# A change to a kernel

A Trainium2 kernel in Tile. Each change is traced through the code before it is run; then its result is given, and at the end why.

## The inputs

From the reference program:

~~~python
D_MODEL = 1024
BATCH = 1
SEQ = 256
DEPTH = 2
F32 = jnp.float32
GRID_W = 64
CTX_LEN = 256
N_BRANCH = 4
MIX_W = 512
HEAD_DIM = 64
RMS_EPS = 1e-6
HY_BANDS = 16
HY_EMB = 1 + 2 * HY_BANDS
HY_FFN = 64
HY_DECAY_TARGET = 1e-2
HY_SHORT_PCT = 0.3
HY_LONG_PCT = 1.5
RW_HEADS = MIX_W // HEAD_DIM
RW_DECAY_RANK = 64
RW_A_RANK = 64
RW_G_RANK = 128
RW_DECAY_SCALE = 0.606531
RW_GN_EPS = 64e-5
RW_SPLITS = (MIX_W, MIX_W, MIX_W, RW_DECAY_RANK, RW_DECAY_RANK, RW_A_RANK, RW_A_RANK, RW_G_RANK)
RW_IN = sum(RW_SPLITS)
S5_GROUP = 16
S5_GROUPS = MIX_W // S5_GROUP
S5_STATE = 64
S5_DT_MIN = 1e-3
S5_DT_MAX = 1e-1
GLA_HEADS = 4
GLA_DK = MIX_W // 2
GLA_DV = MIX_W
GLA_HK = GLA_DK // GLA_HEADS
GLA_HV = GLA_DV // GLA_HEADS
GLA_GATE_RANK = 16
GLA_GATE_NORM = 16.0
GLA_CHUNK = 64
GLA_SPLITS = (GLA_DK, GLA_DK, GLA_DV, GLA_DV, GLA_GATE_RANK, GLA_GATE_RANK)
GLA_IN = sum(GLA_SPLITS)
D_FF = 2816
N_EXPERTS = 8
TOP_K = 2
D_FF_EXPERT = 3584
MOE_BLOCK = 128
N_MOE = DEPTH // 2
~~~

The reference program's inputs, by name, type and shape:

~~~text
x: float32 [1, 256, 1024]
c: float32 [1, 1024]
ctx: float32 [1, 256, 1024]
c_ctx: float32 [1024]
ada_w: float32 [2, 1024, 6144]
ada_b: float32 [2, 6144]
norm_mix_g: float32 [2, 1024]
norm_ffn_g: float32 [2, 1024]
w_in: float32 [2, 1024, 9632]
hy_conv_w: float32 [2, 3, 1536]
hy_conv_b: float32 [2, 1536]
hy_f_w1: float32 [2, 33, 64]
hy_f_b1: float32 [2, 64]
hy_f_w2: float32 [2, 64, 64]
hy_f_b2: float32 [2, 64]
hy_f_w3: float32 [2, 64, 1024]
hy_f_b3: float32 [2, 1024]
hy_bias: float32 [2, 512]
rw_mu: float32 [2, 2, 1920]
rw_w0: float32 [2, 2, 512]
rw_w_up: float32 [2, 2, 64, 512]
rw_a0: float32 [2, 2, 512]
rw_a_up: float32 [2, 2, 64, 512]
rw_g_up: float32 [2, 128, 512]
rw_k_k: float32 [2, 512]
rw_k_a: float32 [2, 512]
rw_r_k: float32 [2, 8, 64]
rw_ln_g: float32 [2, 512]
rw_ln_b: float32 [2, 512]
s5_a_re: float32 [2, 2, 32, 64]
s5_a_im: float32 [2, 2, 32, 64]
s5_log_dt: float32 [2, 2, 32]
s5_b_re: float32 [2, 32, 64, 16]
s5_b_im: float32 [2, 32, 64, 16]
s5_c_re: float32 [2, 32, 16, 64]
s5_c_im: float32 [2, 32, 16, 64]
s5_d: float32 [2, 512]
s5_glu_w: float32 [2, 512, 512]
s5_glu_b: float32 [2, 512]
gla_gate_up: float32 [2, 2, 16, 256]
gla_gate_b: float32 [2, 2, 256]
gla_norm_g: float32 [2, 128]
w_branch: float32 [2, 4, 512, 1024]
w_out: float32 [2, 1024, 1024]
ffn_w1: float32 [1, 1024, 2816]
ffn_w3: float32 [1, 1024, 2816]
ffn_w2: float32 [1, 2816, 1024]
moe_router_w: float32 [1, 1024, 8]
moe_router_b: float32 [1, 8]
moe_w1: float32 [1, 8, 1024, 3584]
moe_w3: float32 [1, 8, 1024, 3584]
moe_w2: float32 [1, 8, 3584, 1024]
final_norm_g: float32 [1024]
~~~

## The kernel

This version passes the check below. Parts that the changes do not touch are left out, as marked.

~~~python
import math
from contextlib import ExitStack
import numpy as np
import concourse.bass as bass
import concourse.tile as tile
from concourse import mybir
F32 = mybir.dt.float32
FR = mybir.dt.float32r
I32 = mybir.dt.int32
U32 = mybir.dt.uint32
AF = mybir.ActivationFunctionType
OP = mybir.AluOpType
# ... lines 13 to 15 left out
NL = 2
T = 256
# ... lines 18 to 184 left out
def host_consts():
# ... lines 186 to 197 left out
    bd = np.zeros((128, 128), f)
    bd[:64, :64] = 1
    bd[64:, 64:] = 1
# ... lines 201 to 205 left out
    sl, tl = s2 % 64, t2 % 64
    crf = ((sl <= tl).astype(f) - (sl <= 31).astype(f)) * same / 16
    cuf = (sl <= tl) * same / 16
    crb = ((sl >= tl).astype(f) - (sl >= 32).astype(f)) * same / 16
    cub = (sl >= tl) * same / 16
    lcf = (sl > tl) * same / 16
    lcb = (sl < tl) * same / 16
    c["glac"] = np.concatenate([crf, cuf, crb, cub, lcf, lcb, (sl <= tl) * same, (sl >= tl) * same],
# ... lines 214 to 239 left out
    c["rwc"] = np.concatenate([mf, mb, bd, rst, np.concatenate([J, J], axis=0), lo16, 1 - lo16], axis=1)
    return c
RWC = {"mf": (0, 128), "mb": (128, 128), "bd": (256, 128), "rst": (384, TT), "J": (384 + TT, 64), "lo": (448 + TT, 1), "hi": (449 + TT, 1)}
# ... lines 243 to 247 left out
NB = (dict(ar=3, bkt=3, B_=2, fv=3, sr=3), dict(ar=3, bkt=3, B_=3, fv=3, sr=3))
SB = ({}, dict(ph=2, sc=2, BT=2))
class Trunk:
# ... lines 251 to 255 left out
        self.PS = ctx.enter_context(tc.tile_pool(name="psum", bufs=1, space=PSUM))
        self.banks(mm=(0, 1, 2), mx=(3, 4, 5, 6, 7))
# ... lines 258 to 285 left out
    def ps(self, name):
        r = self.rings[name]
        b = r[0][r[1] % len(r[0])]
        r[1] += 1
        return self.PS.tile([128, 512], F32, name=f"bank{b}", tag=f"bank{b}", bufs=1)
    def mm_ps(self):
        return self.ps("mm")
    def mx_ps(self):
        return self.ps("mx")
    def mm(self, out, lhsT, rhs, start=True, stop=True):
        return self.nc.tensor.matmul(out, lhsT, rhs, start=start, stop=stop, skip_group_check=True)
    def wsplit(self, src, cols=1024, pool=None, hi="a", lo="p", bufs=None):
        pool = pool or self.W
        out = []
        for o in range(0, cols, 512):
# ... lines 301 to 305 left out
            self.split(w[:, 0:n], wh[:, 0:n], wl[:, 0:n], hi, lo)
# ... lines 307 to 310 left out
    def split(self, x, xh, xl, hi="a", lo="p"):
        nc = self.nc
        if hi == "a":
            nc.scalar.activation(xh, x, AF.Copy)
# ... lines 315 to 319 left out
        self.mm(out, wh, xh, start=start, stop=False)
        self.mm(out, wh, xl, start=False, stop=False)
        self.mm(out, wl, xh, start=False, stop=stop)
# ... lines 323 to 327 left out
    def ada(self, l, r, pool, ring="mx", nb=5):
# ... lines 329 to 337 left out
        pp = self.ps(ring)
# ... lines 339 to 351 left out
        mps = self.ps(ring)
# ... lines 353 to 370 left out
    def norm(self, h, g, sc, sh, out, s0=0, lo=None, pool=None):
        nc = self.nc
        with ExitStack() as es:
            pl = es.enter_context(self.tc.tile_pool(name="normp", bufs=1))
            ts = slice(s0 * T, TT)
            ss = self.mx_ps()
# ... lines 377 to 383 left out
            bc = self.mx_ps()
            for t in range(2 * s0, 4):
                self.mm(bc[:, t * 128:t * 128 + 128], rs[:, t:t + 1].to_broadcast([128, 128]), self.ident)
# ... lines 387 to 394 left out
            nc.vector.scalar_tensor_tensor(am, sc, 1.0, g[:, :, None].to_broadcast([128, 8, 2]), op0=OP.add,
                                           op1=OP.mult)
            for k in range(8):
                for s in range(s0, 2):
                    sl = slice(s * T, s * T + T)
                    b = sh[:, k, s:s + 1]
                    if lo is None:
                        x = out[:, k]
                        nc.vector.scalar_tensor_tensor(x, h[s][:, k], am[:, k, s:s + 1], bc[:, sl], op0=OP.mult,
# ... lines 404 to 407 left out
                    nc.vector.scalar_tensor_tensor(x, h[s][:, k], am[:, k, s:s + 1], bc[:, sl], op0=OP.mult,
                                                   op1=OP.mult)
                    nc.scalar.activation(out[:, k, sl], x, AF.Identity, bias=b)
                    nc.vector.scalar_tensor_tensor(lo[:, k, sl], x, b, out[:, k, sl].bitcast(F32), op0=OP.add,
# ... lines 412 to 418 left out
    def shift(self, p, ts, ct, out):
        nc = self.nc
        s0 = ts.start // T
        pv = p.rearrange("p (s t) -> p s t", s=2)[:, s0:ts.stop // T, :]
        ov = out.rearrange("p (s t) -> p s t", t=T)
        mu0, mu1 = self.v("rw_mu", ct), self.v("rw_mu", 15 + ct)
        nc.scalar.activation(ov, pv, AF.Copy, scale=self.rwm[:, ct:ct + 1])
        nc.vector.scalar_tensor_tensor(ov[:, :, 1:T], pv[:, :, 0:T - 1], mu0, ov[:, :, 1:T], op0=OP.mult, op1=OP.add)
        nc.vector.scalar_tensor_tensor(ov[:, :, 0:T - 1], pv[:, :, 1:T], mu1, ov[:, :, 0:T - 1], op0=OP.mult,
                                       op1=OP.add)
    def rwkv(self, l, dst, yo):
        nc, A, tc = self.nc, self.A, self.tc
        last = l == NL - 1
        full = slice(0, TT)
        ots = slice(T, TT) if last else full
        c0 = 2 if last else 0
        cc = range(c0, 4)
        q0, nq = 2 * c0, 8 - 2 * c0
        no = TT - ots.start
        V_, G_ = nc.vector, nc.gpsimd
        self.banks(mm=(0, 1), mx=(2, 3), bx=(4, 5, 6), po=(7,))
        with ExitStack() as es:
# ... lines 441 to 463 left out
            Wt = R.tile([128, 16, 128], F32, name="Wz")
            G_.memset(Wt, 0.0)
            bd = self.rc("bd")
            def pre(i):
# ... lines 468 to 481 left out
                p = self.mx_ps()
                self.mm(p, bd, t_)
# ... lines 484 to 490 left out
            for i in range(4):
                up, kt, vt, rt, nkk = nxt
                ks = R.tile([128, no], F32, name="ksum")
                U = R.tile([128, 2, 8, 2, 64], F32, name="U")
                SG, AR, BKT, BB, FV, PT = [], [], [], [], [], []
                self.phase(f"rw{l}.{i}.up")
                dec = [self.mm_ps() for _ in range(2)]
                rat = [self.ps("bx") for _ in range(2)]
                for z, (pz, x) in enumerate(((dec, twd), (rat, sad))):
                    for d in range(2):
                        self.mm(pz[d], up[64 * d:64 * d + 64, z], x[64 * d:64 * d + 64, :])
                for d in range(2):
# ... lines 503 to 507 left out
                    way = slice(None, None, 1 - 2 * d)
# ... lines 509 to 511 left out
                    if d == 0:
                        G_.memset(PP[:, :, 0:1], 1.0)
                        Pc, Pv, Pt = PP[:, :, 1:65], PP[:, :, 0:64], cv[:, :, 63]
                    else:
                        G_.memset(PP[:, :, 64:65], 1.0)
# ... lines 517 to 527 left out
                    if d == 0:
                        G_.tensor_copy(ks, kd[:, ots])
                    else:
                        G_.tensor_add(ks, ks, kd[:, ots])
# ... lines 532 to 542 left out
                    if q0:
                        G_.tensor_mul(alr[:, 0:q0], ck[:, 0:q0], rv(Pv)[:, 0:q0])
                    al2 = alr[:, q0:].rearrange("p (c z b) t -> p c z b t", z=2, b=2)
                    ar = al2[:, :, 1]
                    two = (lambda x: x.rearrange("p (c b) t -> p c b t", b=2))
                    G_.tensor_mul(al2[:, :, 0], two(ck[:, q0:]), two(rv(Pv)[:, q0:]))
                    V_.tensor_mul(ar, two(rt.rearrange("p (c t) -> p c t", t=64)), two(Pc[:, q0:8]))
                    bkt = R.tile([128, 8, 128], F32, name="bkt", bufs=NB[l]["bkt"])
                    for q in range(2):
                        pt = self.mx_ps()
# ... lines 553 to 556 left out
                        nc.scalar.activation(bkt[:, 4 * q:4 * q + 4, :], pt, AF.Copy)
                    B_ = R.tile([128, 8, 128], F32, name="B_", bufs=NB[l]["B_"])
                    pt = self.mx_ps()
                    for c2 in range(4):
                        nc.tensor.transpose(pt[:, c2 * 128:c2 * 128 + 128], al2[:, c2 - c0, 0] if c2 >= c0 else alr[:, 2 * c2:2 * c2 + 2], self.ident)
                    nc.scalar.activation(B_[:, :, 0:64], pt.rearrange("p (s k) -> p s k", s=8), AF.Copy)
                    fv = R.tile([128, 8, 2, 64], F32, name="fv", bufs=NB[l]["fv"])
                    pt = self.mx_ps()
                    if d == 0:
                        for c2 in range(4):
                            nc.tensor.transpose(pt[:, c2 * 128:c2 * 128 + 128], vt[:, c2 * 128:c2 * 128 + 128],
                                                self.ident)
                        ev, od = 0, 64
                    else:
                        for o in range(2):
                            sl = slice(64 * o, 64 * o + 64)
                            self.mm(pt[sl], self.rc("J")[sl], FV[0][sl, 1 - o:8:2])
                        ev, od = 64, 0
                    ptv = pt.rearrange("p (c h v) -> p c h v", c=4, h=2)
                    nc.scalar.activation(fv[64:128, 0:8:2], ptv[ev:ev + 64], AF.Copy)
                    nc.scalar.activation(fv[0:64, 1:8:2], ptv[od:od + 64], AF.Copy)
                    sr = R.tile([128, nq, 2, 64], F32, name="sr", bufs=NB[l]["sr"])
                    o = 0 if d == 0 else 128
                    mka, mkr = self.rwc[:, o:o + 64], self.rwc[:, o + 64:o + 128]
                    for lo in (0, 2):
                        w = 2 if lo >= c0 else 1
                        pa = [self.mx_ps()[:, 0:256 * w].rearrange("p (c b z t) -> p c b z t", c=2, b=2, z=w)
                              for _ in range(2)]
                        for e in range(2):
                            c2 = lo + e
                            for par in range(2):
                                for h in range(2):
                                    hs = slice(64 * h, 64 * h + 64)
                                    self.mm(pa[h][:, e, par], BK[hs, c2, 2 * par:2 * par + 2, :],
                                            al2[hs, c2 - c0, :, par] if w == 2 else alr[hs, 2 * c2 + par, :])
                        for h in range(2):
                            sl = slice(2 * lo + h, 2 * lo + 4, 2)
                            V_.tensor_mul(U[:, d, sl], pa[h][:, :, :, 0],
                                          mka[:, None, None, :].to_broadcast([128, 2, 2, 64]))
                            if w == 2:
                                V_.tensor_mul(sr[:, 2 * lo + h - q0:2 * lo + 4 - q0:2], pa[h][:, :, :, 1],
                                              mkr[:, None, None, :].to_broadcast([128, 2, 2, 64]))
                    pt = self.mx_ps()
                    ptv = pt.rearrange("p (s v) -> p s v", s=8)
                    for c2 in range(4):
                        for h in range(2):
                            for par in range(2):
                                kr = 64 * (1 - par)
                                self.mm(ptv[64 * par:64 * par + 64, 2 * c2 + h, :],
                                        U[kr:kr + 64, d, 2 * c2 + h, par], fv[kr:kr + 64, 2 * c2 + par, h, :])
                    nc.scalar.activation(B_[:, :, 64:128], ptv, AF.Copy)
                    self.fill(3 if self.early else FQ[l][i][d])
                    SG.append(sr), AR.append(ar), BKT.append(bkt), BB.append(B_), FV.append(fv), PT.append(pt_)
                self.phase(f"rw{l}.{i}.inv")
                bv = R.tile([128, no], F32, name="bv")
                V_.scalar_tensor_tensor(ks, rt, self.v("rw_rk", i), ks, op0=OP.mult, op1=OP.mult)
                p = self.mx_ps()
                self.mm(p[:, ots], bd, ks)
                V_.tensor_mul(bv, p[:, ots], vt[:, ots])
                At = R.tile([128, 1024], F32, name="Ai")
                Xt = R.tile([128, 1024], F32, name="Xi")
                Pt_ = R.tile([128, 1024], F32, name="Pr")
                lo16, hi16 = self.rc("lo"), self.rc("hi")
                Ai = At[:, 0:512].rearrange("p (t s) -> p t s", t=16)
                A16 = At[:, 512:768].rearrange("p (t s) -> p t s", t=16)
                for q in range(4):
                    b = q % 2
                    src = U[32 * q:32 * q + 32, :, :, q // 2, 32 * b:32 * b + 32].rearrange(
# ... lines 625 to 633 stand in the diff
                G_.memset(Xt[:, 0:512], 0.0)
                G_.memset(Xt[:, 0:512:33], 1.0)
                for s in range(15):
                    n, m = 15 - s, s + 1
                    pv = At[:, 768:768 + n * m].rearrange("p (a b) -> p a b", a=n)
                    V_.tensor_mul(pv, A16[:, s + 1:16, s:s + 1].to_broadcast([128, n, m]),
                                  Xi[:, s:s + 1, 0:m].to_broadcast([128, n, m]))
                    V_.tensor_add(Xi[:, s + 1:16, 0:m], Xi[:, s + 1:16, 0:m], pv)
                nc.scalar.activation(X2n, Xi.rearrange("p t s -> p s t")[:, :, None, :].to_broadcast([128, 16, 2, 16]),
                                     AF.Copy)
                V_.tensor_copy(X2[:, :, 1, :], Xi)
                xt = Pt_[:, 0:512].rearrange("p (t e z) -> p t e z", t=16, e=2)
                xn = Pt_[:, 512:1024].rearrange("p (s e z) -> p s e z", s=16, e=2)
                V_.transpose(Pt_[:, 0:512], Xt[:, 0:512])
                V_.transpose(Pt_[:, 512:1024], Xt[:, 512:1024])
                p1, p2 = self.mx_ps(), self.mx_ps()
                V_.memset(p1[:, 0:256], 0.0)
                V_.memset(p2[:, 0:256], 0.0)
                p1v, p2v = [x[:, 0:256].rearrange("p (z t) -> p z t", z=16) for x in (p1, p2)]
                T1 = At[:, 0:256].rearrange("p (z t) -> p z t", z=16)
                for z in range(16):
                    for q in range(4):
                        r16 = slice(32 * q, 32 * q + 16)
                        o = 32 * (q % 2) + 16
                        self.mm(p1v[r16, z], U[r16, z // 8, z % 8, q // 2, o:o + 16], xn[r16, :, 0, z])
                nc.scalar.activation(T1, p1v, AF.Copy)
                for z in range(16):
                    for q in range(4):
                        r16 = slice(32 * q, 32 * q + 16)
                        self.mm(p2v[r16, z], T1[r16, z], xt[r16, :, 1, z])
                for q in range(4):
                    sl = slice(32 * q, 32 * q + 32)
                    wt = Wt[sl, :, sl].rearrange("p z (e t) -> p e t z", e=2)
# ... lines 667 to 672 stand in the diff
                    y = dst()
                self.fill(FQ[l][i][2])
                if i < 3:
                    nxt = pre(i + 1)
                self.phase(f"rw{l}.{i}.fil")
                self.fill(FQ[l][i][5])
                po = self.ps("po")
                EV, GG, ZZ = [], [], []
                self.phase(f"rw{l}.{i}.b0")
                for d in range(2):
                    Ev = R.tile([128, 4, 2, 64], F32, name="Ev", tag="O" if d else "Ev")
                    EV.append(Ev)
                    B_, fv = BB[d], FV[d]
                    for q in range(2):
# ... lines 687 to 709 stand in the diff
                        nc.scalar.activation(fv[0:64, 4 * q:4 * q + 4:2], fvv[0:64], AF.Copy)
                        V_.tensor_copy(fv[64:128, 4 * q + 1:4 * q + 4:2], fvv[64:128])
                for d in range(2):
                    GT = R.tile([128, 8, 128], F32, name="GT", tag=("S1" if d else "S0") if last else "Ai" if d else "Pr")
                    GG.append(GT)
                    Ev, bkt = EV[d], BKT[d]
                    pts = [self.ps("bx") for _ in range(2)]
                    for pt in pts:
# ... lines 718 to 745 stand in the diff
                    pts = [self.ps("bx") for _ in range(2)]
                    for c2 in cc:
                        for h in range(2):
                            for par in range(2):
                                o = 64 * par
                                self.mm(pts[par][64 * h:64 * h + 64, c2 * 64:c2 * 64 + 64],
                                        Ev[o:o + 64, c2, h], sr[o:o + 64, 2 * c2 + h - q0, par, :])
                    for par in range(2):
                        V_.tensor_add(re[:, par:nq:2],
                                      pts[par][:, c0 * 64:256].rearrange("p (c t) -> p c t", t=64),
                                      ar[:, :, par])
                    for c in range(q0, 8):
                        for h in range(2):
                            self.mm(po[64 * h:64 * h + 64, 64 * c:64 * c + 64], fv[:, c, h, :],
                                    sr[:, 2 * (c // 2) + h - q0, c % 2, :], start=(d == 0 and c == q0), stop=False)
# ... lines 761 to 767 stand in the diff
                O = R.tile([128, TT], F32, name="O")
                nc.scalar.activation(O[:, ots], po[:, ots], AF.Copy)
                pm = self.ps("bx")
                self.mm(pm[:, ots], bd, O[:, ots])
                V_.scalar_tensor_tensor(O[:, ots], pm[:, ots], -1.0 / 64, O[:, ots], op0=OP.mult, op1=OP.add)
                sq = R.tile([128, TT], F32, name="gsq", tag="Ev")
                nc.scalar.activation(sq[:, ots], O[:, ots], AF.Square)
                pm = self.ps("bx")
                self.mm(pm[:, ots], bd, sq[:, ots])
                nc.scalar.activation(sq[:, ots], pm[:, ots], AF.Sqrt, bias=self.eps[:, 1:2], scale=1.0 / 64)
                V_.reciprocal(sq[:, ots], sq[:, ots])
                V_.scalar_tensor_tensor(O[:, ots], O[:, ots], self.v("rw_lng", i), sq[:, ots], op0=OP.mult,
                                        op1=OP.mult)
                V_.scalar_tensor_tensor(O[:, ots], O[:, ots], self.v("rw_lnb", i), bv, op0=OP.add, op1=OP.add)
                pg = self.ps("bx")
                self.mm(pg[:, ots], up[:, 2], sgd)
                V_.tensor_mul(y[:, i, ots.start - yo:TT - yo], O[:, ots], pg[:, ots])
        self.banks(mm=(0, 1, 2), mx=(3, 4, 5, 6, 7))
        return y
    def gla(self, l, dst, yo):
        nc, A, tc = self.nc, self.A, self.tc
        last = l == NL - 1
        full, lat = slice(0, TT), slice(T, TT)
        ots = lat if last else full
        t0 = 2 if last else 0
        tts = range(t0, 4)
        nt = 4 - t0
        y = dst()
        with ExitStack() as es:
            R = es.enter_context(tc.tile_pool(name="gl1", bufs=1))
            R2 = es.enter_context(tc.tile_pool(name="gl2", bufs=2))
            cst = R.tile([128, 1024], F32, name="glac")
            nc.scalar.dma_start(cst, A["glac"])
            gup = R.tile([33, 512], F32, name="glaup")
            nc.scalar.dma_start(gup, A["gla_up"][l])
            ngh = R.tile([128, 1], F32, name="glangh")
            nc.vector.tensor_scalar(ngh, self.v("gla_ng"), 0.5, None, op0=OP.mult)
            def perm(x):
                return x[:, lat].rearrange("p (r c) -> p c r", r=4)
            def evac(o, p, scale=1.0, s0=0):
                if s0 == 0:
                    nc.scalar.activation(o[:, 0:T], p[:, 0:T], AF.Copy, scale=scale)
                nc.scalar.activation(o[:, lat].rearrange("p (c r) -> p c r", r=4), perm(p), AF.Copy, scale=scale)
            gdT = R.tile([33, TT], F32, name="gdT")
            p = self.proj(l, "glagd", full, lo="v")
            evac(gdT[0:32], p[0:32])
            nc.gpsimd.memset(gdT[32:33, :], 1.0)
            lg = R.tile([128, 4, 512], F32, name="lg")
            ex = R.tile([128, 4, 512], F32, name="lge")
            for t in range(4):
                p = self.mx_ps()
                self.mm(p, gdT[:, t * 128:t * 128 + 128], gup)
# ... lines 820 to 829 left out
            for i in range(2):
                p = self.proj(l, f"glaq{i}", ots, lo="v")
                evac(qt[:, i], p, 0.125, 1 if last else 0)
            vt = R.tile([128, 4, 512], F32, name="gv")
            for i in range(4):
# ... lines 835 to 837 left out
                p = self.mx_ps()
                for t in range(4):
                    nc.tensor.transpose(p[:, t * 128:t * 128 + 128], vf[:, t * 128:t * 128 + 128], self.ident)
                nc.scalar.activation(vt[:, :, i * 128:i * 128 + 128], p.rearrange("p (t f) -> p t f", t=4), AF.Copy)
            kT = R.tile([128, 4, 2, 128], F32, name="gkT")
            for i in range(2):
                p = self.mx_ps()
                for t in range(4):
                    nc.tensor.transpose(p[:, t * 128:t * 128 + 128], kt[:, i, t * 128:t * 128 + 128], self.ident)
                nc.scalar.activation(kT[:, :, i, :], p.rearrange("p (t d) -> p t d", t=4), AF.Copy)
            kL = R.tile([128, 4, 2, 256], F32, name="gkL")
            for t in range(4):
                p = self.mx_ps()
# ... lines 851 to 854 left out
                nc.vector.tensor_mul(kL[:, t], kL[:, t],
                                     kT[:, t].rearrange("p i f -> p (i f)")[:, None, :].to_broadcast([128, 2, 256]))
# ... lines 857 to 862 left out
            for i in range(2):
                EE, QQ, SS, KK = [], [], [], []
                for d in range(2):
                    E = R2.tile([128, 4, 2, 128], F32, name="gE", bufs=2)
                    En = R2.tile([128, 4, 128], F32, name="gEn", bufs=1)
                    for q in range(2):
                        p = self.mx_ps()
# ... lines 870 to 872 left out
                        pv = p.rearrange("p (t b f) -> p t b f", t=2, b=2)
                        nc.scalar.activation(E[:, 2 * q:2 * q + 2], pv, AF.Exp)
                        nc.scalar.activation(En[:, 2 * q:2 * q + 2], pv[:, :, 0, :], AF.Exp, scale=-1.0)
                    qq = R2.tile([128, 4, 2, 128], F32, name="gqq", bufs=2)
                    kk = R2.tile([128, 4, 128], F32, name="gkk", bufs=2)
                    nc.vector.tensor_mul(qq[:, t0:4], E[:, t0:4],
                                         qt[:, i].rearrange("p (t f) -> p t f", t=4)[:, t0:4, None, :].to_broadcast(
# ... lines 880 to 884 left out
                    for par in range(2):
                        p = self.mx_ps()
                        o = 64 * par
# ... lines 888 to 894 left out
                    for n in range(7):
                        c, cn = order[n], order[n + 1]
                        u = pu[c % 2][:, (c // 2) * 128:(c // 2) * 128 + 128]
                        if n == 0:
                            nc.vector.tensor_copy(S[:, cn], u)
                        else:
                            lastcol = 64 * (c % 2) + (63 if d == 0 else 0)
                            nc.vector.scalar_tensor_tensor(S[:, cn], S[:, c], E[:, c // 2, 1, lastcol:lastcol + 1], u,
                                                           op0=OP.mult, op1=OP.add)
                    QQ.append(qq), SS.append(S), KK.append(kk)
                for h in range(2):
                    o = 64 * h
                    for d in range(2):
                        p = self.mx_ps()
# ... lines 909 to 911 left out
                        nc.vector.copy_predicated(scz[h, d][:, t0:4],
                                                  msk[:, None, :].to_broadcast([128, nt, 128]),
# ... lines 914 to 916 left out
                    po = self.mx_ps()
                    for t in tts:
                        tgt = po[:, t * 128:t * 128 + 128]
                        self.mm(tgt, sc[:, t, :], vt[:, t, (2 * i + h) * 128:(2 * i + h) * 128 + 128], start=True,
                                stop=False)
                        for par in range(2):
                            c = 2 * t + par
                            for d in range(2):
                                if c == (0 if d == 0 else 3):
                                    continue
                                self.mm(tgt[64 * par:64 * par + 64], QQ[d][o:o + 64, t, 1, 64 * par:64 * par + 64],
                                        SS[d][o:o + 64, c, :], start=False, stop=(d == 1))
                    nc.scalar.activation(Ot[:, t0:4, 2 * i + h, :], po.rearrange("p (t f) -> p t f", t=4)[:, t0:4],
                                         AF.Copy)
# ... lines 931 to 943 left out
            nc.vector.tensor_mul(Ot[:, t0:4].rearrange("p t h f -> p (t h) f"),
                                 Ot[:, t0:4].rearrange("p t h f -> p (t h) f"),
                                 st[:, 0:n16][:, :, None].to_broadcast([128, n16, 128]))
            for h in range(4):
                p = self.mx_ps()
                for t in tts:
                    nc.tensor.transpose(p[:, t * 128:t * 128 + 128], Ot[:, t, h, :], self.ident)
                if not last:
# ... lines 952 to 979 left out
    def s5(self, l, y, yo):
        nc, A, tc = self.nc, self.A, self.tc
        last = l == NL - 1
        cw = 32 if last else 64
        cl = 64 - cw
        ots = slice(T, TT) if last else slice(0, TT)
        V_, G_ = nc.vector, nc.gpsimd
        with ExitStack() as es:
# ... lines 988 to 991 left out
            par = R.tile([128, 3, 32], F32, name="s5par")
            nc.scalar.dma_start(par, A["s5p"][l])
# ... lines 994 to 999 left out
            are, aim, ldt = par[:, 0], par[:, 1], par[:, 2]
# ... lines 1001 to 1004 left out
            with tc.tile_pool(name="s50", bufs=1) as Q:
                Vt = Q.tile([128, 32, 4, 16], F32, name="s5V")
                pv = [self.ps(q) for q in ("pd", "pd", "mx", "ot")]
                for j in range(4):
                    for k2, (wh, wl) in enumerate(self.wsplit(A["win"][l, WIN[f"s5{j}"]])):
                        k = 2 * j + k2
                        for tl in range(4):
                            xh, xl = self.hh[:, k, tl:TT:4], self.hl[:, k, tl:TT:4]
                            self.mm(pv[tl], xh, wh, start=(k == 0), stop=False)
                            self.mm(pv[tl], xh, wl, start=False, stop=False)
                            self.mm(pv[tl], xl, wh, start=False, stop=(k == 7))
# ... lines 1016 to 1022 left out
                jx = cst[:, 0:16][:, None, :].to_broadcast([128, 32, 16])
                G_.tensor_mul(pm, zr[:, :, None].to_broadcast([128, 32, 16]), jx)
# ... lines 1025 to 1029 left out
                G_.tensor_mul(pt, red[:, :, None].to_broadcast([128, 32, 16]), jx)
# ... lines 1031 to 1033 left out
                G_.tensor_mul(pw[:, 0], pw[:, 0], pm)
                G_.tensor_mul(pw[:, 1], pw[:, 1], pm)
# ... lines 1036 to 1052 left out
                G_.memset(FB[:, :, 32, :], 0.0)
                fr_b, fi_b = [f[:, :, None].to_broadcast([128, 32, 16]) for f in (fre, fim)]
                V_.tensor_mul(FB[:, 0, 0:32], fr_b, bcB[:, 0])
                G_.tensor_mul(pt, fi_b, bcB[:, 1])
                V_.tensor_sub(FB[:, 0, 0:32], FB[:, 0, 0:32], pt)
                V_.tensor_mul(FB[:, 1, 0:32], fr_b, bcB[:, 1])
                G_.tensor_mul(pk, fi_b, bcB[:, 0])
                V_.tensor_add(FB[:, 1, 0:32], FB[:, 1, 0:32], pk)
                for tl in range(4):
                    nc.scalar.activation(Vt[:, :, tl, :], pv[tl].rearrange("p (g q) -> p g q", g=32), AF.Copy)
                for g4 in range(8):
                    p = self.mx_ps()
                    for g in range(4):
                        self.nc.tensor.transpose(p[0:64, g * 128:g * 128 + 128], Vt[:, 4 * g4 + g], self.ident)
                    pv = p.rearrange("p (g c h) -> p g c h", g=4, h=2)
                    nc.scalar.activation(uC[0:64, 4 * g4:4 * g4 + 4], pv[0:64, :, :, 0], AF.Copy)
                    V_.tensor_copy(uC[64:128, 4 * g4:4 * g4 + 4], pv[0:64, :, :, 1])
                    self.fill(1)
            Q = es.enter_context(tc.tile_pool(name="s52", bufs=1))
            NB = self.s5bufs
# ... lines 1073 to 1075 left out
            kk = slice(cl, 64)
            for b in range(4):
# ... lines 1078 to 1080 left out
                pd = [self.ps("pd") for _ in range(2)]
                for hb in range(2):
                    gs = slice(8 * b + 4 * hb, 8 * b + 4 * hb + 4)
                    def outer(o, c, kind, eng, src):
                        eng.tensor_mul(o, pw[:, c, gs, kind:kind + 8][:, :, :, None].to_broadcast(sh),
                                       src[:, :, None, :].to_broadcast(sh))
# ... lines 1087 to 1093 left out
                    outer(f4(tmp), 1, 0, G_, bcC[:, 1, gs])
# ... lines 1095 to 1097 left out
                    outer(f4(tmp), 1, 0, G_, bcC[:, 0, gs])
# ... lines 1099 to 1109 left out
                    outer(f4(tmp), 1, 8, G_, FB[:, 1, gs])
# ... lines 1111 to 1113 left out
                    outer(f4(tmp), 1, 8, G_, FB[:, 0, gs])
# ... lines 1115 to 1117 left out
                    for c in range(2):
                        p = self.mx_ps()
                        for g in range(4):
                            nc.tensor.transpose(p[:, g * 128:g * 128 + 128], WB[:, c, g], self.ident)
                        nc.scalar.activation(BT[:, c].rearrange("p g f -> p (g f)"), p, AF.Copy)
                    self.phase(f"s5{l}.{b}.{hb}.X")
                    X = Q.tile([128, 2, 4, 64], F32, name="s5X", bufs=SB[l].get("X", 1))
                    p = self.mx_ps()
# ... lines 1126 to 1128 left out
                    nc.scalar.activation(X[0:64].rearrange("p c g k -> p (c g k)"), p[0:64], AF.Copy)
                    nc.scalar.activation(X[64:128].rearrange("p c g (s k) -> p (c g s) k", s=2)[:, :, ::-1],
                                         p[64:128].rearrange("p (g k) -> p g k", k=32), AF.Copy)
# ... lines 1132 to 1135 left out
                    G_.tensor_mul(ph, rd8[:, gs][:, :, None].to_broadcast([128, 4, 64]),
                                  cst[:, 16:80][:, None, :].to_broadcast([128, 4, 64]))
# ... lines 1138 to 1140 left out
                    nc.scalar.activation(D0, r8[:, gs][:, :, None].to_broadcast([128, 4, 64]), AF.Copy)
                    G_.memset(D0[:, :, 0:1], 0.0)
                    Z = Q.tile([128, 2, 4, 64], F32, name="s5Z", bufs=SB[l].get("Z", 1))
                    ta = Q.tile([128, 2, 4, 64], F32, name="s5a", bufs=SB[l].get("a", 1))
                    G_.memset(Z[:, :, :, 0:1], 0.0)
                    a_, z_ = slice(0, 63), slice(1, 64)
                    for c in range(2):
                        V_.tensor_mul(Z[:, c, :, z_], X[:, c, :, a_], cs_t[:, :, z_])
                        G_.tensor_mul(ta[:, c, :, z_], X[:, 1 - c, :, a_], sn_t[:, :, z_])
                    V_.tensor_add(Z[:, 0, :, z_], Z[:, 0, :, z_], ta[:, 0, :, z_])
                    V_.tensor_sub(Z[:, 1, :, z_], Z[:, 1, :, z_], ta[:, 1, :, z_])
                    S = Q.tile([128, 2, 4, 64], F32, name="s5S", bufs=SB[l].get("S", 1))
                    for c in range(2):
                        V_.tensor_tensor_scan(fl(S[:, c]), fl(D0), fl(Z[:, c]), 0.0, OP.mult, OP.add)
# ... lines 1155 to 1159 left out
                    for c in range(2):
                        V_.tensor_mul(u1[:, c, :, kk], S[:, c, :, kk], cs_t[:, :, kk])
                        G_.tensor_mul(u2[:, c, :, kk], S[:, 1 - c, :, kk], sn_t[:, :, kk])
# ... lines 1163 to 1169 left out
                nc.scalar.activation(mc[:, :, 112:240], pf, AF.Copy)
                nc.scalar.activation(mc[:, :, 0:112], pb[:, :, 0:112], AF.Copy)
# ... lines 1172 to 1175 left out
                gb = slice(8 * b, 8 * b + 8)
# ... lines 1177 to 1184 left out
                py = self.ps("ot")
# ... lines 1186 to 1203 left out
                for th in range(2):
                    p = self.ps("ot")
# ... lines 1206 to 1209 left out
                    pv = p[:, 0:4 * rr_].rearrange("p (t h c) -> p t h c", t=4, h=2)
                    for h in range(2):
                        nc.scalar.activation(
                            y[64 * h:64 * h + 64, b, :].rearrange("p (c t) -> p t c", t=8)[:, 4 * th:4 * th + 4],
                            pv[0:64, :, h], AF.Copy)
# ... lines 1215 to 1217 left out
            pg = [self.ps(q)[:, 0:n] for q in ("pd", "pd", "mx", "mx")]
# ... lines 1219 to 1228 left out
    def hyena(self, l, y, yo):
        nc, A, tc = self.nc, self.A, self.tc
        last = l == NL - 1
# ... lines 1232 to 1234 left out
        with ExitStack() as es:
# ... lines 1236 to 1239 left out
            with tc.tile_pool(name="hy0", bufs=1, side="right") as Q:
# ... lines 1241 to 1261 left out
                hs = Q.tile([128, 2, 2, 512], F32, name="hys")
# ... lines 1263 to 1284 left out
            R2 = es.enter_context(tc.tile_pool(name="hy2", bufs=self.hybufs, side="right"))
            def conv(name, i, ct, out):
                p = self.proj(l, f"hy{name}{i}", ots, lo="v")
                pv = p.rearrange("p (s t) -> p s t", s=2)[:, s0:2, :]
# ... lines 1289 to 1294 left out
            for i in range(4):
# ... lines 1296 to 1309 left out
                for kt in range(2):
                    p = self.ps("hx")
                    U = p.rearrange("p (b s c) -> p b s c", b=2, s=2)[:, :, s0:2]
# ... lines 1313 to 1343 left out
    def fillers(self, l, gd, gs):
        nc = self.nc
        if l == 0:
            with self.tc.tile_pool(name="adap", bufs=1, side="right") as pool:
# ... lines 1348 to 1381 left out
    def merge(self, l, acc, gt1, h, pool):
# ... lines 1383 to 1391 left out
        for d in range(8):
# ... lines 1393 to 1396 left out
            for s in range(s0, 2):
                sl = slice((s - s0) * T, (s - s0) * T + T)
# ... lines 1399 to 1401 left out
    def ffn(self, h, hh, hl, gt2):
        nc, A, tc = self.nc, self.A, self.tc
        NF = DFF // 128
        with ExitStack() as es:
# ... lines 1406 to 1420 left out
            for d in range(8):
# ... lines 1422 to 1428 left out
                for s in range(2):
                    sl = slice(s * T, s * T + T)
# ... lines 1431 to 1490 left out
    def moe_pass(self, h, gt2, base, hf, q, G, slots, hfs=None):
        nc, A, tc = self.nc, self.A, self.tc
        with ExitStack() as es:
# ... lines 1494 to 1536 left out
            R2 = es.enter_context(tc.tile_pool(name=f"mq{base}", bufs=1, side="right"))
            X = [R2.tile([128, 8, 4, CAP], FR, name=f"mX{z}") for z in range(2)]
            PT = R2.tile([128, 8, T], F32, name="mPT")
# ... lines 1540 to 1622 left out
                            old, py = pp, [self.ps("py"), self.ps("py")]
# ... lines 1624 to 1647 left out
    def run(self):
# ... lines 1649 to 1658 left out
        hs = ExitStack()
# ... lines 1660 to 1668 left out
        with tc.tile_pool(name="ada0", bufs=1) as pl:
# ... lines 1670 to 1672 left out
        for l in range(NL):
            last = l == NL - 1
# ... lines 1675 to 1681 left out
            with ExitStack() as es:
# ... lines 1683 to 1691 left out
                if self.dumps and f"hn{l}" in self.dumps:
                    t = self.nc.dram_tensor(f"dbg_hn{l}", [128, 8, TT], F32, kind="ExternalOutput").ap()
                    with tc.tile_pool(name="dbg", bufs=1) as db:
# ... lines 1695 to 1705 left out
                def br(nm, m, y, where):
# ... lines 1707 to 1712 left out
                    with tc.tile_pool(name="brp", **where) as B_:
# ... lines 1714 to 1737 left out
                with tc.tile_pool(name="ys5", bufs=1) as YS:
# ... lines 1739 to 1768 left out
                with tc.tile_pool(name="mg", bufs=1) as mg:
# ... lines 1770 to 1834 left out
~~~

## The check

Each version is built for the chip and then run in the instruction-level simulator with its race detector on. The run must end, and the outputs must be finite and agree with the reference within bounds. A version can fail by a data race, a semaphore race, a deadlock, NaN or inf, wrong values, a read of memory that it has not written, or a refusal by the build. The simulator fills memory that was never written with NaN and refuses most reads of bytes that still belong to an earlier tile. Tile gives a tile its slot at its first write; tiles of one tag take their slots in the order in which the code first writes them, while other ready work may be reordered; a deadlock over slots is found when the kernel is built. The race detector takes semaphore waits and drains, with what follows from them, as order. Queue order serves between TensorE's matmuls and transposes, except in the row-tile case below; on another engine it does not order a compute instruction's write after an earlier compute instruction's read, whatever the distance. It also counts as data races, when nothing orders them, two engines on one PSUM bank and 32-partition quadrant, reads included; two matmuls from different row tiles of one tiling mode into one bank and quadrant; and two Pool instructions in which different Q7 cores both read or both write the same 16 partitions, the cores being counted from each operand's start partition. A wait on an engine's compute instruction covers its earlier compute instructions. Most reads of SBUF or PSUM bytes last written under another tensor's name are refused, padding included.

## Change 1, to the kernel above

~~~diff
--- before.py
+++ after.py
@@ -625,9 +625,6 @@
                         "p d s (e t) -> p t e (d s)", e=2)
                     V_.transpose(Ai[32 * q:32 * q + 32], src)
                 V_.scalar_tensor_tensor(A16, Ai[:, :, 0:16], lo16, Ai[:, :, 16:32], op0=OP.mult, op1=OP.add)
-                U2 = R.tile([128, 2, 8, 32], F32, name="U2")
-                for o in (0, 64):
-                    G_.tensor_copy(U2[o:o + 32], U[o:o + 32, :, :, o // 64, 32:64])
                 X2 = Xt[:, 0:512].rearrange("p (t e s) -> p t e s", t=16, e=2)
                 X2n = Xt[:, 512:1024].rearrange("p (s e t) -> p s e t", s=16, e=2)
                 Xi = X2[:, :, 0, :]
@@ -667,6 +664,24 @@
                     nc.scalar.activation(wt[:, 0], xt[sl, :, 0, :], AF.Copy, scale=lo16[sl])
                     V_.scalar_tensor_tensor(wt[:, 1], xt[sl, :, 1, :], hi16[sl], p2v[sl].rearrange("p z t -> p t z"),
                                             op0=OP.mult, op1=OP.add)
+                p1, p2 = self.mx_ps(), self.mx_ps()
+                p1v, p2v = [x.rearrange("p (z t) -> p z t", z=16) for x in (p1, p2)]
+                Wn = Pt_[:, 0:512].rearrange("p (z t) -> p z t", z=16)
+                T2 = At[:, 512:1024].rearrange("p (z t) -> p z t", z=16)
+                for o in (0, 64):
+                    sl = slice(o, o + 32)
+                    V_.transpose(Wn[sl], Wt[sl, :, sl])
+                for z in range(16):
+                    for o in (0, 64):
+                        self.mm(p1v[o + 32:o + 64, z], U[o:o + 32, z // 8, z % 8, o // 64, 32:64], Wn[o:o + 32, z])
+                nc.scalar.activation(T2[32:64], p1v[32:64], AF.Copy)
+                V_.tensor_copy(T2[96:128], p1v[96:128])
+                for z in range(16):
+                    for o in (0, 64):
+                        hi = slice(o + 32, o + 64)
+                        self.mm(p2v[o:o + 32, z], T2[hi, z], Wt[hi, z, hi])
+                nc.scalar.activation(Wt[0:32, :, 32:64], p2v[0:32], AF.Copy)
+                V_.tensor_copy(Wt[64:96, :, 96:128], p2v[64:96])
                 while self.early:
                     self.fill(1)
                 if i == 0:
@@ -687,23 +702,7 @@
                         py = self.ps("bx")
                         pv = py.rearrange("p (s c) -> p s c", s=4)
                         for s in range(4):
-                            self.mm(pv[:, s, :], Wt[:, 8 * d + 4 * q + s, :], B_[:, 4 * q + s, :], start=(s == 0),
-                                    stop=False)
-                        y12 = R.tile([128, 2, 4, 128], F32, name="y12", tag=("S0" if q == 0 else "S1") if last else "Ai" if q == 0 else "Xi")
-                        y1, y2 = y12[:, 0], y12[:, 1]
-                        nc.scalar.activation(y1, pv, AF.Copy)
-                        p2 = self.ps("bx")
-                        p2v = p2.rearrange("p (s c) -> p s c", s=4)
-                        for s in range(4):
-                            for o in (0, 64):
-                                self.mm(p2v[o + 32:o + 64, s, :], U2[o:o + 32, d, 4 * q + s, :], y1[o:o + 32, s, :])
-                        V_.tensor_copy(y2[32:64], p2v[32:64])
-                        nc.scalar.activation(y2[96:128], p2v[96:128], AF.Copy)
-                        for s in range(4):
-                            for o in (32, 96):
-                                sl = slice(o, o + 32)
-                                self.mm(pv[sl, s, :], Wt[sl, 8 * d + 4 * q + s, sl], y2[sl, s, :], start=False,
-                                        stop=(s == 3))
+                            self.mm(pv[:, s, :], Wt[:, 8 * d + 4 * q + s, :], B_[:, 4 * q + s, :])
                         nc.scalar.activation(Ev[:, 2 * q:2 * q + 2].rearrange("p c h k -> p (c h) k"),
                                              pv[:, :, 0:64], AF.Copy)
                         fvv = pv.rearrange("p (c h) f -> p c h f", h=2)[:, :, :, 64:128]
@@ -718,28 +717,33 @@
                         self.mm(pt.rearrange("p (c k) -> p c k", c=4), self.identr,
                                 self.identr[:, None, :].to_broadcast([128, 4, 128]), start=True, stop=False)
                     for c2 in range(4):
-                        for par in range(2):
-                            o = 64 * par
-                            self.mm(pts[par][:, c2 * 128:c2 * 128 + 128], Ev[o:o + 64, c2],
-                                    bkt[o:o + 64, 2 * c2 + par, :], start=False)
-                    for par in range(2):
-                        V_.tensor_mul(GT[:, par:8:2, :], pts[par].rearrange("p (c k) -> p c k", c=4),
-                                      bd[:, None, :].to_broadcast([128, 4, 128]))
+                        for h in range(2):
+                            hs = slice(64 * h, 64 * h + 64)
+                            for par in range(2):
+                                o = 64 * par
+                                self.mm(pts[par][hs, c2 * 128 + 64 * h:c2 * 128 + 64 * h + 64], Ev[o:o + 64, c2, h],
+                                        bkt[o:o + 64, 2 * c2 + par, hs], start=False)
+                    V_.tensor_copy(GT[:, 0:8:2, :], pts[0].rearrange("p (c k) -> p c k", c=4))
+                    nc.scalar.activation(GT[:, 1:8:2, :], pts[1].rearrange("p (c k) -> p c k", c=4), AF.Copy)
                 self.fill(FQ[l][i][3])
                 self.phase(f"rw{l}.{i}.b1")
                 orders = ((0, 1, 2, 3, 4, 5, 6, 7), (3, 2, 1, 0, 7, 6, 5, 4))
                 for d in range(2):
-                    Z = R.tile([128, 8, 128], F32, name="Z", tag="Z" if d else "Z0" if last else "Xi")
+                    Z = R.tile([128, 8, 64], F32, name="Z", tag="Z" if d else "Z0")
                     G_.memset(Z[:, orders[d][0], :], 0.0)
                     ZZ.append(Z)
                 for n in range(7):
                     for d in range(2):
                         Z, c, cn = ZZ[d], orders[d][n], orders[d][n + 1]
                         pz = self.ps("bx")
-                        self.mm(pz[:, 0:128], BKT[d][:, c, :], FV[d][:, c], start=True, stop=(n == 0))
+                        for h in range(2):
+                            hs = slice(64 * h, 64 * h + 64)
+                            self.mm(pz[hs, 0:64], BKT[d][:, c, hs], FV[d][:, c, h], start=(h == 0), stop=(n == 0))
                         if n:
-                            self.mm(pz[:, 0:128], GG[d][:, c, :], Z[:, c, :], start=False)
-                        V_.tensor_scalar(Z[:, cn, :], pz[:, 0:128], PT[d][:, c:c + 1], None, op0=OP.mult)
+                            for h in range(2):
+                                hs = slice(64 * h, 64 * h + 64)
+                                self.mm(pz[hs, 0:64], GG[d][hs, c, hs], Z[hs, c, :], start=False)
+                        V_.tensor_scalar(Z[:, cn, :], pz[:, 0:64], PT[d][:, c:c + 1], None, op0=OP.mult)
                 for d in range(2):
                     Ev, Z, fv, sr, ar = EV[d], ZZ[d], FV[d], SG[d], AR[d]
                     re = R.tile([128, nq, 64], F32, name="re", bufs=2)
@@ -761,7 +765,7 @@
                     for c in range(q0, 8):
                         for h in range(2):
                             hs = slice(64 * h, 64 * h + 64)
-                            self.mm(po[hs, 64 * c:64 * c + 64], Z[hs, c, hs], re[hs, c - q0, :], start=False,
+                            self.mm(po[hs, 64 * c:64 * c + 64], Z[hs, c, :], re[hs, c - q0, :], start=False,
                                     stop=(d == 1 and c == 7))
                 self.fill(FQ[l][i][4])
                 self.phase(f"rw{l}.{i}.fin")
~~~

### Trace

1. The diff in order.
   - Hunk 1 drops `U2` and its two Pool copies.
   - Hunk 2 takes two `mx` tiles (banks 2 and 3) and views `Wn` in `Pt_` and `T2` in `At`. It adds two DVE transposes, 32 + 32 matmuls and four evacuations, the last two into `Wt`.
   - Hunk 3 drops `y12`, `y1`, `y2` and their `bx` tile, leaving one matmul per `s`.
   - Hunk 4 cuts the `GT` products to 64x64 diagonal blocks, replaces the `bd` product by copies, shrinks `Z` to `[128, 8, 64]` under `Z`/`Z0`, and splits the `pz` matmuls by head.
   - Hunk 5 reads `Z[hs, c, :]`.

2. Is the algebra of hunk 2 right? The old code formed y_lo = A⁻¹b_lo and then y_hi = D⁻¹b_hi + D⁻¹·B·y_lo, with `Wt` diagonal blocks holding transposed inverses and `U2` holding Bᵀ. In the new code `Wn` is A⁻¹, and `p1v` is (Bᵀ)ᵀA⁻¹ = B·A⁻¹ on rows o+32..o+63. Then `p2v[o:o+32]` = `T2`ᵀ·D⁻ᵀ = (D⁻¹BA⁻¹)ᵀ. That is the lhsT block for rows lo, columns hi, and it lands in `Wt[0:32, :, 32:64]` and `Wt[64:96, :, 96:128]`. For z=0, 8 and 15 the `U` index (z//8, z%8) equals the old (d, 4q+s). The algebra agrees.

3. Are the bytes in hunk 2 written before they are read? `p1v` is 16 x 32 = 512 columns. For o=0 the matmuls write partitions 32..63, for o=64 partitions 96..127, and exactly those are evacuated. `T2` is written on 32..63 and 96..127, and only those rows feed the second product. `Wn` is filled on 0..31 and 64..95, again the rows read. `Pt_[:, 0:512]` held `xt`, whose readers (the second z loop and the `wt` writes) precede the transposes in code, and the order is tracked per tile. `At[:, 512:1024]` held `A16` and the product scratch, both finished. All of it is covered.

4. Do the row tiles of hunk 2 collide in PSUM? Row tile 0 writes quadrant 1 and row tile 64 writes quadrant 3. In the second product row tile 32 writes quadrant 0 and row tile 96 quadrant 2. No bank x quadrant receives two row tiles. ACT and DVE evacuate different quadrants of one bank, which the Trainium skill's PSUM page permits. Each matmul has start=True on its own columns, so clearing earlier bits costs nothing.

5. Does `Wt` keep its zeros? The opening `G_.memset(Wt, 0.0)` covers it. Four diagonal blocks plus two upper blocks are rewritten per i, and the transpose reads only diagonal blocks. Stale upper blocks of trip i-1 are replaced before the `pv` matmuls of trip i. Hunk 3 is then a full product, with start=True on each disjoint 128-column slice and nothing accumulated. That holds.

6. Hunk 4, `GT`. The identity matmul with start=True covers all four quadrants and 512 columns. `pts[0]` then receives only row tile 0 and `pts[1]` only row tile 64. For c2=3, h=1 the output is partitions 64..127, columns 448..511, with lhsT 64x64 and rhs 64x64. Off-diagonal blocks hold the identity's zeros, so dropping `bd` changes no value. Tags `Pr`/`Ai` (or `S0`/`S1`) remain, with one fewer user. No slot cycle arises: `Pt_` and `At` have no reader after the `Wt` update.

7. Space: layer 0 gains `Z0` at 2048 bytes, while `U2` (2 x 8 x 32 x 4 = 2048 bytes) disappears and `Z` falls from 4096 to 2048. The `Xi` slot stays for `Xt`. There is no growth.

8. Hunk 4, shapes of `pz`. `BKT[d][:, c, hs]` is [128, 64], `FV[d][:, c, h]` is [128, 64], output `pz[hs, 0:64]`. The recurrence uses `GG[d][hs, c, hs]` and `Z[hs, c, :]`, which is the old diagonal block. For the two `GG` matmuls, row tile 0 goes to quadrants 0-1 and row tile 64 to quadrants 2-3, so no row-tile conflict appears between them. `Z[:, orders[d][0], :]` is zeroed and the other slots are written before use.

9. Do the start flags of `pz` reach every quadrant? The line is `self.mm(pz[hs, 0:64], ..., start=(h == 0), stop=(n == 0))`. For h=0 the output is partitions 0..63, start=True, so bits are cleared in quadrants 0 and 1. For h=1 the output is partitions 64..127 with start=False. The Trainium skill's PSUM page says that a first matmul clears the bank only on the 32-partition quadrants it writes. Quadrants 2 and 3 keep the bits left by earlier users of that bank.

10. Which bits are left there? `pz` comes from `bx`, banks 4, 5, 6. The last users before the first trip are `pts` tiles, written by the identity matmul over 128 partitions and all columns, and a `py` or `pts` tile in the third bank, also full height. Every bit in columns 0..63 of quadrants 2 and 3 is therefore set. So for n=0, d=0, h=1, the product is added to an old tile's numbers, such as identity plus Ev·bkt entries. No memset of `pz` stands before it.

11. Middle and last trips: the 14 `pz` tiles rotate over three banks. At n=3, d=0 (the 7th tile) the bank last held the 4th tile (n=1, d=1). Its rows 64..127 are finite old partial sums with bits set, and h=1 adds to them. The n=6 trips do the same. The corrupted value is scaled by `PT` into `Z[64:128, cn]`, multiplies on through `GG`, and enters `po` for the odd head. By contrast, the `po` line's `start=(d == 0 and c == q0)` is true for both h, so that bank is cleared in all quadrants.

12. Could an order or another flag hide this? Tensor queue order only fixes that h=0 precedes h=1, and its clear does not extend to quadrants 2 and 3. The later `GG` matmul also has start=False. Nothing else touches the bits. The stale operands are finite, since each was produced by complete matmuls, so NaN is not what follows. The accumulation is a matmul output write rather than an operand read of foreign bytes; a refusal as a stale read is conceivable, but the printed lines do not require it.

13. Hunk 5 matches the new `Z` shape: K=64, M=64, N=64. The `Wt` rebuild and `GT` copies should hold. The fault of steps 9 to 11 occurs on every schedule, in both layers, for every odd head. The forecast is finite but wrong outputs, with a refusal over stale PSUM bytes as the lesser alternative.

Verdict before the run: it gives wrong values (chance of passing: 6 in 100).

### Result

The version read memory that it had not written, or went out of bounds.

~~~text
RuntimeError: Attempt to read data for psum tensor bank5_1710 (id: 60) accessed memory that's potentially conflicting with
  - bank5_1622 (line 290, 
~~~

## Trying a fix

Step 9 found it; step 12's refusal is what appeared. `bank5_1710`, likely a `pz` tile of ring `bx`, adds at h=1 onto bytes of `bank5_1622`, allocated at line 290, inside `ps`; the message is cut there. Each head's first matmul needs its own start.

~~~diff
--- before.py
+++ after.py
@@ -739,5 +739,5 @@
                         for h in range(2):
                             hs = slice(64 * h, 64 * h + 64)
-                            self.mm(pz[hs, 0:64], BKT[d][:, c, hs], FV[d][:, c, h], start=(h == 0), stop=(n == 0))
+                            self.mm(pz[hs, 0:64], BKT[d][:, c, hs], FV[d][:, c, h], start=True, stop=(n == 0))
                         if n:
                             for h in range(2):
~~~

With start=True for both heads, h=0 clears quadrants 0 and 1 and h=1 clears quadrants 2 and 3, so neither erases the other and both `GG` matmuls add to fresh bits. No tile, byte or instruction is added. The remaining risk is a second fault hidden later in the run, such as the rebuilt `Wt` blocks or the diagonal `GT` copies giving wrong values; steps 2 to 6 make that unlikely. Chance of passing: 88 in 100.

The patched version passed the check.

The pass confirms that a start for each head in `pz` removes the refusal, and that the outputs then agree within bounds; the patched version was not run on a chip. The patch cures the fault: it changes one flag, adds no wait and gives up no part of the change. The other hunks passed only together with it, so none is proven by itself. No other printed line needs the same mend.

## Why change 1 failed

The rule is in the Trainium skill's PSUM page: `first_mm` clears written-bits only in the 32-partition quadrants that the matmul writes, and a matmul without it adds wherever a bit is set. Before the change one matmul with `start=True` wrote all 128 partitions of `pz[:, 0:128]`, so its clear reached all four quadrants. By the same page a chip would silently add stale partial sums for odd heads (not run).

The trace in hindsight. Steps 9 to 11 found the real line and mechanism, but the example in step 10 is wrong. By the printed lines the last three `bx` tiles before the first trip are all `pts`, and their rows 64..127, columns 0..63 hold the off-diagonal zeros of step 6. On a chip the first three `pz` tiles would thus add zeros, and the wrong sums would begin at the fourth (n=1, d=1). Step 6 also miscounts users: the diff takes one from each of the tags `Ai`, `S0` and `S1`, but none from `Pr`. Step 12 went wrong in turning it into an outcome: "The accumulation is a matmul output write rather than an operand read of foreign bytes". It assumed, without testing against the stated check, that an add into PSUM is no read. Adding where a bit is set needs the old value, and the check says that "Most reads of SBUF or PSUM bytes last written under another tensor's name are refused". Since `self.PS.tile` gives each `pz` a new tile, the run stops at such a matmul, before any output can be compared. Step 13 then ranked "finite but wrong outputs" first, which describes the chip rather than the simulator. The patched version bears out its other judgement, that the `Wt` rebuild and `GT` copies should hold, as far as one check of them together can.

To carry over. When one matmul is split by output partitions, give the first matmul of every written quadrant a `start=True`, or, on trn2 and with `skip_group_check=True` as this kernel's `mm` passes it, zero those bytes with VectorE first and set no start in any of the matmuls. Without either, a `start=False` onto bits left set by an earlier tile of the bank is an add on the chip and a refused read in this simulator.
